# A change to a kernel

A Trainium2 kernel in raw Bass. Each change is traced through the code before it is run; then its result is given, and at the end why.

## The inputs

From the reference program:

~~~python
D_MODEL = 1024
BATCH = 1
SEQ = 256
DEPTH = 2
ATT_HEADS = 4
ATT_HEAD_DIM = 64
ATT_WIDTH = ATT_HEADS * ATT_HEAD_DIM
DILATED_PATTERNS = ((128, 1), (512, 4), (2048, 16))
POOL_WINDOWS = (2, 4, 8, 16)
POOL_GROUP_DIM = 64
POOL_WIDTH = len(POOL_WINDOWS) * POOL_GROUP_DIM
DN_HEADS = 4
DN_HEAD_DIM = 128
DN_WIDTH = DN_HEADS * DN_HEAD_DIM
DN_CONV = 4
DN_CHUNK = 64
MIX_WIDTH = ATT_WIDTH + POOL_WIDTH + DN_WIDTH
IN_SPLITS = (ATT_WIDTH, ATT_WIDTH, ATT_WIDTH, POOL_WIDTH,
             DN_WIDTH, DN_WIDTH, DN_WIDTH, DN_WIDTH, DN_HEADS, DN_HEADS)
IN_WIDTH = sum(IN_SPLITS)
D_FF = 2816
ROPE_THETA = 10000.0
EPS = 1e-6
kernel_name = "hybrid_dilated_pool_deltanet_macaron"
_drawn_inputs = setup_inputs
def setup_inputs(seed: int = 0) -> dict:
    key = jax.random.key(seed)
    ks = jax.random.split(key, 24)
    nrm = lambda kk, shape, fan_in: jax.random.normal(kk, shape, jnp.float32) * (fan_in ** -0.5)
    gain = lambda kk, shape: 1.0 + 0.05 * jax.random.normal(kk, shape, jnp.float32)
    L = DEPTH
    x = jax.random.normal(ks[0], (BATCH, SEQ, D_MODEL), jnp.float32)
    positions = jnp.broadcast_to(jnp.arange(SEQ, dtype=jnp.int32), (BATCH, SEQ))
    dt = jnp.exp(jax.random.uniform(ks[12], (L, DN_HEADS), jnp.float32,
                                    math.log(1e-3), math.log(1e-1)))
    dt_bias = dt + jnp.log(-jnp.expm1(-dt))
    a_log = jnp.log(jax.random.uniform(ks[11], (L, DN_HEADS), jnp.float32, 1.0, 16.0))
    return {
        "x": x,
        "positions": positions,
        "ffn1_norm": gain(ks[1], (L, D_MODEL)),
        "ffn1_w_gate": nrm(ks[2], (L, D_MODEL, D_FF), D_MODEL),
        "ffn1_w_up": nrm(ks[3], (L, D_MODEL, D_FF), D_MODEL),
        "ffn1_w_down": nrm(ks[4], (L, D_FF, D_MODEL), D_FF),
        "mix_norm": gain(ks[5], (L, D_MODEL)),
        "w_in": nrm(ks[6], (L, D_MODEL, IN_WIDTH), D_MODEL),
        "pool_w": nrm(ks[7], (L, len(POOL_WINDOWS), POOL_GROUP_DIM, POOL_GROUP_DIM), POOL_GROUP_DIM),
        "pool_scale": gain(ks[8], (L, POOL_WIDTH)),
        "dn_conv_w": nrm(ks[9], (L, DN_CONV, 3 * DN_WIDTH), DN_CONV),
        "dn_a_log": a_log,
        "dn_dt_bias": dt_bias,
        "dn_out_norm": gain(ks[13], (L, DN_HEAD_DIM)),
        "w_out": nrm(ks[14], (L, MIX_WIDTH, D_MODEL), MIX_WIDTH),
        "ffn2_norm": gain(ks[15], (L, D_MODEL)),
        "ffn2_w_gate": nrm(ks[16], (L, D_MODEL, D_FF), D_MODEL),
        "ffn2_w_up": nrm(ks[17], (L, D_MODEL, D_FF), D_MODEL),
        "ffn2_w_down": nrm(ks[18], (L, D_FF, D_MODEL), D_FF),
        "final_norm": gain(ks[19], (D_MODEL,)),
    }
def setup_inputs(seed=0):
    import zlib
    import numpy as np
    out = dict(_drawn_inputs(seed))
    spreads = {}
    factors = {}
    for name, (base, spread) in spreads.items():
        noise = np.random.default_rng([zlib.crc32(name.encode()), seed]).standard_normal(out[name].shape)
        drawn = base * np.exp(spread * noise) if base else spread * noise
        out[name] = jnp.asarray(drawn.astype(out[name].dtype))
    for name, factor in factors.items():
        out[name] = (out[name] * factor).astype(out[name].dtype)
    return out
~~~

## The kernel

This version passes the check below. Parts that the changes do not touch are left out, as marked.

~~~python
import math
from contextlib import ExitStack
import numpy as np
import concourse.bass as bass
from concourse import mybir
F32 = mybir.dt.float32
F32R = mybir.dt.float32r
I32 = mybir.dt.int32
ALU = mybir.AluOpType
ACT = mybir.ActivationFunctionType
AX = mybir.AxisListType
P = 128
D_MODEL = 1024
SEQ = 256
# ... lines 15 to 17 left out
HALVES = SEQ // P
KT = D_MODEL // P
# ... lines 20 to 25 left out
    layer, n = layer + n // 3, n % 3
# ... lines 27 to 34 left out
DN_HEADS = 4
DN_SCALE = 128 ** -0.5
TAPS = 4
UNITS = HALVES * DN_HEADS
# ... lines 39 to 41 left out
SLOTS = 6
OUT_PIECES = KT
OUT_ORDER = (2, 3, 0, 1, 4, 5, 6, 7)
POS_GATES, POS_QK, POS_V, POS_Z, POS_LATE, FIRST_OUT = 6, 7, 15, 19, 23, 25
ATT_EARLY = 6
ATT_BANKS = (0, 1, 2, 0, 1, 2, 2, 3)
MIX_SLOTS = [0, 1, 3, 4, 2, 5] * 3 + [0, 1, 3, 4, 2, 0, 1] + [5, 3, 4, 2, 0, 1, 5, 2]
MIX_PIECES = len(MIX_SLOTS)
assert MIX_PIECES == FIRST_OUT + OUT_PIECES
FFN_PIECES = 3 * TILES
LAYER_PIECES = 2 * FFN_PIECES + MIX_PIECES
MIX_BASE = FFN_PIECES
# ... lines 54 to 60 left out
def mix_occupant(i):
    for q in range(i - 1, -1, -1):
        if MIX_SLOTS[q] == MIX_SLOTS[i]:
            return q
# ... lines 65 to 75 stand in the diff
C_FIRST = C_ONES + P
# ... lines 77 to 83 stand in the diff
C_END = C_GATE + 2 * DN_HEADS
R_CONV = 0
# ... lines 86 to 88 left out
def constants():
    c = np.zeros((P, C_END), np.float32)
    r, k = np.arange(P)[:, None], np.arange(P)[None, :]
# ... lines 92 to 99 stand in the diff
        c[:, C_LEVEL + n * EVEN:C_LEVEL + (n + 1) * EVEN] = full.reshape(P, -1, 2, s)[:, :, 0, :].reshape(P, EVEN)
    c[:, C_GATE:C_GATE + GATES] = r % GATES == np.arange(GATES)[None, :]
    c[:, C_ONES:C_ONES + P] = 1.0
    for n, away in enumerate((0, P, 0)):
        d = away + r - k
        count = np.zeros_like(d)
# ... lines 106 to 111 left out
        at = C_POOL + g * (SEQ + P)
# ... lines 113 to 119 left out
    def __init__(self, sem, per_layer, start=0):
        self.sem, self.per_layer, self.start = sem, per_layer, start
    def at(self, layer, n):
        return self.sem, layer * self.per_layer + n + self.start
def build(nc, x, positions, ffn1_norm, ffn1_w_gate, ffn1_w_up, ffn1_w_down, mix_norm, w_in, pool_w,
# ... lines 125 to 127 left out
    with ctx:
        def sb(name, shape, dt=F32):
            return ctx.enter_context(nc.sbuf_tensor(name, shape, dt))
        def signal(name, per_layer=0, start=0):
            return Signal(ctx.enter_context(nc.semaphore(name)), per_layer, start)
        cst = sb("cst", [P, C_END])
        xr = sb("xr", [P, HALVES, D_MODEL])
        X = sb("X", [P, KT, 2, SEQ], F32R)
        Xh, Xl = X[:, :, 0, :], X[:, :, 1, :]
        raw = sb("raw", [P, SLOTS, D_MODEL])
        Wh = sb("Wh", [P, SLOTS, D_MODEL], F32R)
        Wl = sb("Wl", [P, SLOTS, D_MODEL], F32R)
# ... lines 140 to 171 left out
        dec = sb("dec", [P, UNITS, P])
        grow = sb("grow", [P, UNITS, P])
        arena_at = nc.sbuf_base
        arena = sb("arena", [P, 4 * UNITS * P])
        four = nc.alloc_sbuf_tensor_at("four", [P, 4, UNITS, P], F32, offset=arena_at)
        X0 = nc.alloc_sbuf_tensor_at("X0", [P, KT, 2, SEQ], F32R, offset=arena_at)
# ... lines 178 to 185 stand in the diff
        kT = sb("kT", [P, 2, SEQ])
        pr = sb("pr", [P, 2, 3 * P])
# ... lines 188 to 207 left out
        bank = [ctx.enter_context(nc.psum_tensor(f"bank{i}", [P, NW], F32)) for i in range(8)]
# ... lines 209 to 237 left out
        hi_cast = signal("hi_cast", LAYER_PIECES)
# ... lines 239 to 256 left out
        xs_hi = signal("xs_hi", 4)
        xs_lo = signal("xs_lo", 4)
# ... lines 259 to 277 left out
        proj = signal("proj", 16)
# ... lines 279 to 288 left out
        gates_proj = signal("gates_proj", 1)
# ... lines 290 to 300 left out
        diff_done = signal("diff_done", 2)
# ... lines 302 to 304 left out
        lt_seen = signal("lt_seen", 2)
        at_done = signal("at_done", 4)
# ... lines 307 to 314 stand in the diff
        pm_done = signal("pm_done", 2 * N_LEVELS)
        dd_done = signal("dd_done", 2 * N_LEVELS)
        dt_done = signal("dt_done", 2 * len(LEVELS))
        dt_edge = signal("dt_edge", 4)
# ... lines 319 to 345 left out
        att_in = signal("att_in", 8)
# ... lines 347 to 369 left out
        def cols(ap, layer, first, width=P):
            return ap[layer, :, bass.ds(first, width)].rearrange("(k p) c -> p k c", p=P)
        def piece(t, s):
            return t[:, s, :].rearrange("p (k c) -> p k c", k=KT)
        block = ctx.enter_context(nc.Block())
        @block.sync
        def _(sp):
            for c in range(HALVES):
                sp.dma_start(xr[:, c, :], x[0, c * P:(c + 1) * P, :]).then_inc(x_in[c].sem, 16)
            def load(layer, index, s, src, dst):
                sp.wait_ge(*lo_cast.at(layer, index - SLOTS + 1))
                sp.dma_start(dst, src).then_inc(landed[s].sem, 16)
# ... lines 382 to 388 left out
            def load_ffn(layer, f):
                if f == 1:
                    gate, up, down = FFN[f]
                    for s in (3, 4, 0, 1, 5, 2):
                        t, j = divmod(s, 3)
                        last = max(i for i in range(MIX_PIECES) if MIX_SLOTS[i] == s)
                        sp.wait_ge(*lo_cast.at(layer, MIX_BASE + last + 1))
                        src = (cols(gate, layer, t * P), cols(up, layer, t * P), down[layer, t * P:(t + 1) * P, :])[j]
                        sp.dma_start(raw[:, s, :] if j == 2 else piece(raw, s), src).then_inc(landed[s].sem, 16)
# ... lines 398 to 405 left out
            for layer in range(DEPTH):
                load_ffn(layer, 0)
                for i in range(MIX_PIECES):
                    s, q = MIX_SLOTS[i], mix_occupant(i)
                    sp.wait_ge(*lo_cast.at(layer, MIX_BASE + q + 1 if q >= 0
                                           else FFN_BASE[0] + FFN_PIECES - SLOTS + s + 1))
                    if i < FIRST_OUT:
# ... lines 413 to 417 left out
                        src = cols(w_in, layer, first, width)
                        dst = raw[:, s, 0:KT * width].rearrange("p (k c) -> p k c", k=KT)
                    else:
                        k = OUT_ORDER[i - FIRST_OUT]
                        src, dst = w_out[layer, k * P:(k + 1) * P, :], raw[:, s, :]
                    sp.dma_start(dst, src).then_inc(landed[s].sem, 16)
# ... lines 424 to 433 left out
        def _(pool):
# ... lines 435 to 497 left out
            pool.dma_start(cst[:, C_FIRST:], consts[:, C_FIRST:]).then_inc(masks_in.sem, 16)
            for layer in range(DEPTH):
                ffn(layer, 0)
                for p in range(KT // 2):
                    b = slice(2 * p, 2 * p + 2)
                    pool.wait_ge(*xs_hi.at(layer, p + 1))
                    nc.gpsimd.tensor_tensor(Xl[:, b, :], xs[:, b, :], Xh[:, b, :].bitcast(F32),
                                            ALU.subtract).then_inc(xs_lo.sem, 1)
# ... lines 506 to 513 stand in the diff
                                        ALU.mult).then_inc(tri_g.sem, 1)
                for c in range(HALVES):
                    pool.wait_ge(*lt_raw.at(layer, 2 * c + 2))
                    pool.sem_inc(lt_seen.sem, 1)
                    u = LT[:, 4 * c:4 * c + 4, :]
                    nc.gpsimd.affine_select(out=u, in_=u, compare_op=ALU.not_equal, fill=one, base=0,
# ... lines 520 to 540 left out
        def _(pe):
            for s, n in ((gates_done, 2), (ups_done, 2), (downs_done, 2)):
                pe.sem_inc(s.sem, n)
            def turn_norms():
                pe.wait_ge(norms_in.sem, 16 * 3)
                norms = 3 * DEPTH * KT
                nc.tensor.transpose(bank[7][:, 0:norms], nrm_rows, cst[0:norms, C_IDENT:C_IDENT + norms]).then_inc(
                    norms_turned.sem, 1)
            def turn_params():
                pe.wait_ge(rows_in.sem, 16 * 3)
                for l in range(DEPTH):
                    nc.tensor.transpose(bank[2][:, l * P:l * P + R_END], prm_rows[:, l, :],
                                        cst[0:R_END, C_IDENT:C_IDENT + R_END]).then_inc(prm_turned.sem, 1)
            def three(outp, lh, ll, rh, rl, start, stop):
                nc.tensor.matmul(outp, lh, rh, start=start, stop=False)
                nc.tensor.matmul(outp, lh, rl, start=False, stop=False)
                return nc.tensor.matmul(outp, ll, rh, start=False, stop=stop)
            def column_piece(outp, s, ready=None):
                for k in range(KT):
                    if ready is not None and k % 2 == 0:
                        ready(k // 2)
                    m = three(outp, piece(Wh, s)[:, k, :], piece(Wl, s)[:, k, :], Xh[:, k, :], Xl[:, k, :],
                              k == 0, k == KT - 1)
                return m
            def wide_piece(b, s, layer, index):
                pe.wait_ge(*hi_cast.at(layer, index + 1))
# ... lines 567 to 590 left out
            def first_pair(layer, f, between):
                n, T, base = 2 * f, f * TILES, FFN_BASE[f]
                def half(b, s, i, wait=False):
                    if i == 0:
                        pe.wait_ge(*hi_cast.at(layer, base + s + 1))
# ... lines 596 to 631 left out
            def att_part(layer, j, ks, ready=None):
# ... lines 633 to 635 left out
                s0, s1, t = MIX_SLOTS[pos], MIX_SLOTS[pos + 1], slice(c * P, (c + 1) * P)
                xh, xl = (X0h, X0l) if early else (Xh, Xl)
                pair = slice(s0, s1 + 1, s1 - s0)
# ... lines 639 to 646 left out
            def enter_mixer(layer):
                def ready(i):
                    block_ready(layer, 1, i)
                def split(pos):
                    pe.wait_ge(*lo_cast.at(layer, MIX_BASE + pos + 1))
# ... lines 652 to 738 left out
            def mixer(layer):
                def split(i):
                    pe.wait_ge(*lo_cast.at(layer, MIX_BASE + i + 1))
                pe.wait_ge(masks_in.sem, 16)
                enter_mixer(layer)
                for i in range(8):
                    split(POS_QK + i)
                    if i == 0:
                        pe.wait_ge(*att_read.at(layer, ATT_EARLY))
                    if i == 1:
                        pe.wait_ge(*gates_copied.at(layer, 1))
                    column_piece(bank[i][:, 0:SEQ], MIX_SLOTS[POS_QK + i],
                                 (lambda p: pe.wait_ge(*xs_lo.at(layer, p + 1))) if i == 0 else None).then_inc(proj.sem, 1)
                for h in range(2):
                    split(POS_V + h)
                    pe.wait_ge(*convd.at(layer, 2 + h))
                    column_piece(bank[1 + h][:, 0:SEQ], MIX_SLOTS[POS_V + h]).then_inc(proj.sem, 1)
# ... lines 756 to 770 left out
                for h in (2, 3):
# ... lines 772 to 778 left out
                    column_piece(bank[(5 + h) % 8][:, 0:SEQ], MIX_SLOTS[POS_V + h]).then_inc(proj.sem, 1)
                def z_piece(h):
                    split(POS_Z + h)
                    pe.wait_ge(*ln2.at(layer, 2 + h))
                    column_piece(bank[4 + h][:, 0:SEQ], MIX_SLOTS[POS_Z + h]).then_inc(proj.sem, 1)
# ... lines 784 to 795 left out
                for n in range(4):
# ... lines 797 to 806 left out
                    for j in range(2):
                        c, h = divmod(2 * n + j, DN_HEADS)
                        t = slice(c * P, (c + 1) * P)
# ... lines 810 to 819 stand in the diff
                    for h in range(DN_HEADS):
                        m = nc.tensor.transpose(bank[6 + c][:, h * P:(h + 1) * P], VT[:, h, c * P:(c + 1) * P], ident)
# ... lines 822 to 826 left out
                def turn_qk():
                    pe.wait_ge(*roped.at(layer, 4))
                    for j in range(2):
                        for c in range(HALVES):
                            for pair in range(2):
# ... lines 832 to 856 stand in the diff
                    if n == 0:
                        pe.wait_ge(*d0_done.at(layer, c + 1))
                        pe.wait_ge(*z_act.at(layer, c + 1))
# ... lines 860 to 867 stand in the diff
                def level_d(n, c):
                    pe.wait_ge(*pm_done.at(layer, 2 * n + c + 1))
                    if n == 0:
                        pe.wait_ge(*v_copied.at(layer, c + 1))
# ... lines 872 to 879 stand in the diff
                    pe.wait_ge(*d_done.at(layer, 6 + c + 1))
# ... lines 881 to 935 stand in the diff
                    b = bank[h % 2]
                    if h >= 2:
# ... lines 938 to 977 left out
                def out_quarter(pos, c, n):
                    s, k = MIX_SLOTS[FIRST_OUT + pos], OUT_ORDER[pos]
                    return three(acc[c][n][:, :], Xh[:, k, c * P:(c + 1) * P], Xl[:, k, c * P:(c + 1) * P],
                                 Wh[:, s, n * NW:(n + 1) * NW], Wl[:, s, n * NW:(n + 1) * NW],
                                 pos == 0, pos == KT - 1)
                def out_product(pos):
                    out_ready_for(pos)
                    for c in range(HALVES):
                        for n in range(2):
# ... lines 987 to 992 stand in the diff
                m.then_inc(vn_ps.sem, 1)
                scores(0)
                scores(1)
                pe.wait_ge(*att_read.at(layer, 8))
                for j in range(2):
                    for a in range(2):
                        g = 2 * j + a
                        at = C_POOL + g * (SEQ + P)
                        u = slice(768 + g * POOL_DIM, 768 + (g + 1) * POOL_DIM)
                        ob = bank[2 + j][a * POOL_DIM:(a + 1) * POOL_DIM, :]
                        nc.tensor.matmul(ob[:, 0:SEQ], big[:, 0, u], cst[:, at:at + SEQ], start=True, stop=False,
                                         skip_group_check=True)
                        m = nc.tensor.matmul(ob[:, P:SEQ], big[:, 1, u], cst[:, at + SEQ:at + SEQ + P],
# ... lines 1006 to 1011 stand in the diff
                m.then_inc(st_ps.sem, 1)
# ... lines 1013 to 1089 left out
        def _(act):
            def hi(s):
                return nc.scalar.activation(Wh[:, s, :], raw[:, s, :], ACT.Copy).then_inc(hi_cast.sem, 1)
            def hi_mix(layer, i):
                s = MIX_SLOTS[i]
                act.wait_ge(landed[s].sem, layer * landed[s].per_layer
                            + 16 * (SLOT_USES_FFN + MIX_SLOTS[:i].count(s) + 1))
                sig, n = mix_free(i)
                act.wait_ge(*sig.at(layer, n))
                if i == POS_GATES:
                    nc.scalar.activation(gate_weights[:, :, 0, :], gate_raw, ACT.Copy).then_inc(hi_cast.sem, 1)
                else:
                    hi(s)
# ... lines 1103 to 1120 left out
            def norm_final():
# ... lines 1122 to 1133 left out
                nc.scalar.activation(big[:, 1, 0:NW], big[:, 1, 0:NW], ACT.Copy, scale=stat[:, 1, 7:8]).then_inc(out_act.sem, 1)
                act.wait_ge(out_act.sem, 1)
                act.dma_start(out[0, P:SEQ, 0:NW], big[:, 1, 0:NW]).then_inc(out_written.sem, 16)
            def enter(layer, n):
# ... lines 1138 to 1142 left out
                def split(j):
                    k = SPLIT_ORDER[j]
                    if j % 4 >= 2:
                        act.wait_ge(*xl_done.at(layer, 8 * n + j - 1))
                    nc.scalar.activation((X0h if n == 1 else Xh)[:, k, :], xt(n, k), ACT.Copy,
                                         scale=nrm_all[:, n, layer, k:k + 1]).then_inc(xh_done.sem, 1)
# ... lines 1149 to 1177 left out
            def gate_low(layer, f, t, par):
# ... lines 1179 to 1181 left out
                nc.scalar.activation(low[:, 0, par, :], gbank[par][:, SEQ:], ACT.Copy).then_inc(glow_done.sem, 1)
# ... lines 1183 to 1186 left out
            def up_low(layer, f, t, par):
# ... lines 1188 to 1190 left out
                nc.scalar.activation(low[:, 1, par, :], ubank[par][:, SEQ:], ACT.Copy).then_inc(ulow_done.sem, 1)
            def hidden_high(layer, f, t, par):
# ... lines 1193 to 1195 left out
                nc.scalar.activation(aH[:, par, :], hid[:, par, :], ACT.Copy).then_inc(ah_done.sem, 1)
# ... lines 1197 to 1217 left out
            def last_step(layer, f, follow):
# ... lines 1219 to 1226 left out
                nc.scalar.activation(aH[:, 1, 0:P], hid[:, 1, 0:P], ACT.Copy).then_inc(half_ah.sem, 1)
                act.wait_ge(*mul_done.at(layer, (f + 1) * TILES))
                nc.scalar.activation(aH[:, 1, P:], hid[:, 1, P:], ACT.Copy).then_inc(ah_done.sem, 1)
# ... lines 1230 to 1239 left out
            def mixer(layer):
# ... lines 1241 to 1243 left out
                def conv_first(i):
                    col = R_CONV + 3 * 3 * DN_HEADS + tap_row(i)
                    act.wait_ge(*proj.at(layer, i + 1))
# ... lines 1247 to 1264 left out
                def z_silu(h):
                    act.wait_ge(*proj.at(layer, 13 + h))
                    nc.scalar.activation(SZ[:, h, :], bank[(4, 5, 2, 3)[h]][:, 0:SEQ],
                                         ACT.Silu).then_inc(z_act.sem, 1)
                def copy_half(j):
                    g, c = divmod(j, 2)
                    at = slice(2 * g * P, (2 * g + 2) * P)
                    act.wait_ge(*att_in.at(layer, j + 1))
                    src = bank[ATT_BANKS[j]][:, 0:2 * P]
                    if j < ATT_EARLY:
                        act.wait_ge(*rcol_done.at(layer, c + 1))
                        act.wait_ge(*ss_done.at(layer, 8))
                        op = nc.scalar.activation(big[:, c, at], src, ACT.Copy, scale=stat[:, c, 7:8])
                    else:
                        op = nc.scalar.activation(big[:, c, at], src, ACT.Copy)
                    op.then_inc(att_read.sem, 1)
                def scaled_high(p):
                    b = slice(2 * p, 2 * p + 2)
                    act.wait_ge(*xs_raw.at(layer, 2 * p + 2))
                    nc.scalar.activation(Xh[:, b, :], xs[:, b, :], ACT.Copy).then_inc(xs_hi.sem, 1)
# ... lines 1285 to 1288 left out
                copy_half(2)
                hi_mix(layer, 6)
                scaled_high(0)
                scaled_high(1)
                hi_mix(layer, 7)
# ... lines 1294 to 1302 stand in the diff
                act.wait_ge(*prm_set.at(layer, 1))
                for i in range(8):
                    hi_mix(layer, i + 12)
# ... lines 1306 to 1335 left out
                for c in range(HALVES):
                    act.wait_ge(*diff_done.at(layer, c + 1))
# ... lines 1338 to 1340 left out
                z_silu(0)
                z_silu(1)
                for i in range(8, 12):
                    conv_silu(i)
# ... lines 1345 to 1351 stand in the diff
                    nc.scalar.activation(V[:, 4 * c:4 * c + 4, :].rearrange("p u d -> p (u d)"), bank[6 + c][:, :],
                                         ACT.Copy).then_inc(v_copied.sem, 1)
                act.wait_ge(*k_turned.at(layer, 1))
                nc.scalar.activation(Kn.rearrange("p u d -> p (u d)"), bank[0][:, :], ACT.Copy).then_inc(k_copied.sem, 1)
                for n, s in enumerate(LEVELS):
# ... lines 1357 to 1383 stand in the diff
                    nc.scalar.activation(DT[0:HALF, 4 * c:4 * c + 4, HALF:],
                                         bank[6 + c][0:HALF, 0:4 * HALF].rearrange("p (u s) -> p u s", u=4),
                                         ACT.Copy).then_inc(dt_edge.sem, 1)
                copy_half(7)
                for j in range(2):
                    act.wait_ge(*qk_turned.at(layer, j + 1))
                    nc.scalar.activation((qT, kT)[j][:, :, :].rearrange("p a t -> p (a t)"), bank[j][:, :],
                                         ACT.Copy).then_inc(qk_copied.sem, 1)
# ... lines 1392 to 1411 left out
                def copy_weights(h):
                    act.wait_ge(*pr_turned.at(layer, h + 1))
                    nc.scalar.activation(prT[:, h % 2, :], bank[7][:, 0:3 * P], ACT.Copy).then_inc(pr_copied.sem, 1)
                act.wait_ge(*st_ps.at(layer, 1))
                nc.scalar.activation(St.rearrange("p u d -> p (u d)"), bank[7][:, :], ACT.Copy).then_inc(st_done.sem, 1)
# ... lines 1417 to 1419 left out
                nc.scalar.activation(O[:, 0:4, :].rearrange("p u d -> p (u d)"), bank[4][:, :],
                                     ACT.Copy).then_inc(o_done.sem, 1)
                for j in range(2):
                    act.wait_ge(*pool_ps.at(layer, j + 1))
                    nc.scalar.activation(pooled[:, j, :], bank[2 + j][:, 0:SEQ], ACT.Copy).then_inc(pool_copied.sem, 1)
# ... lines 1425 to 1437 left out
                nc.scalar.activation(Xh[:, 0, :], bank[4][:, 0:SEQ], ACT.Copy).then_inc(att_hi.sem, 1)
# ... lines 1439 to 1441 left out
                nc.scalar.activation(Xh[:, 1, :], bank[5][:, 0:SEQ], ACT.Copy).then_inc(att_hi.sem, 1)
                for c in range(HALVES):
                    act.wait_ge(*y_gated.at(layer, c + 1))
                    nc.scalar.activation(Xh[:, 4:8, c * P:(c + 1) * P], Yf[:, 4 * c:4 * c + 4, :],
                                         ACT.Copy).then_inc(y_hi.sem, 1)
                hi_mix(layer, 31)
                hi_mix(layer, 32)
            act.dma_start(cst[:, 0:C_FIRST], consts[:, 0:C_FIRST]).then_inc(consts_in.sem, 16)
# ... lines 1450 to 1479 left out
        def _(dve):
# ... lines 1481 to 1483 left out
            def lo_piece(layer, index, s):
                dve.wait_ge(*hi_cast.at(layer, index + 1))
                lo(s)
            def lo_mix(layer, i):
                lo_piece(layer, MIX_BASE + i, MIX_SLOTS[i])
            def lo_gates(layer):
                dve.wait_ge(*hi_cast.at(layer, MIX_BASE + POS_GATES + 1))
# ... lines 1491 to 1504 left out
            def enter(layer, n, update_quarter=None):
                def split(j):
                    k = SPLIT_ORDER[j]
                    dve.wait_ge(*xh_done.at(layer, 8 * n + j + 1))
                    h, l = (X0h, X0l) if n == 1 else (Xh, Xl)
                    nc.vector.scalar_tensor_tensor(l[:, k, :], xt(n, k), nrm_all[:, n, layer, k:k + 1],
                                                   h[:, k, :].bitcast(F32), ALU.mult, ALU.subtract).then_inc(xl_done.sem, 1)
# ... lines 1512 to 1593 left out
            def step(layer, f, t, par):
                s = 3 * (1 - par)
                def cast(j):
                    dve.wait_ge(*hi_cast.at(layer, t * 3 + (FFN_BASE[f] + 3 + j + 1)))
# ... lines 1598 to 1659 left out
            def mixer(layer):
                def conv_rest(i):
                    src = ([bank[b] for b in range(8)] + [bank[1], bank[2], bank[7], bank[0]])[i]
# ... lines 1663 to 1688 left out
                lo_mix(layer, 4)
                lo_mix(layer, 5)
                take_root(layer, 1)
                dve.wait_ge(*rb_done.at(layer, 2))
# ... lines 1693 to 1704 stand in the diff
                lo_mix(layer, 20)
                conv_rest(8)
                lo_mix(layer, 21)
# ... lines 1708 to 1744 left out
                for c in range(HALVES):
# ... lines 1746 to 1750 left out
                    op.then_inc(diff_done.sem, 1)
                dve.wait_ge(*eg_done.at(layer, 1))
                nc.vector.tensor_scalar(neg_e[:, 0:8], eg[:, 0:8], -1.0, None, ALU.mult).then_inc(neg_eg.sem, 1)
                def unit_gram(n):
# ... lines 1755 to 1758 left out
                    for j in range(2):
                        u = 2 * n + j
                        op = nc.vector.scalar_tensor_tensor(LT[:, u, :], b[:, j, 1, :], beta[:, u:u + 1], dec[:, u, :],
                                                            ALU.mult, ALU.mult)
                    op.then_inc(lt_raw.sem, 1)
                    nc.vector.tensor_tensor(aT[:, 2 * n:2 * n + 2, :], b[:, :, 0, :], dec[:, 2 * n:2 * n + 2, :],
                                            ALU.mult).then_inc(at_done.sem, 1)
# ... lines 1766 to 1783 stand in the diff
                        if n:
                            turn_blocks(n, c)
                        dve.wait_ge(*p_done.at(layer, 2 * n + c + 1))
                        nc.vector.tensor_tensor(PM[:, 4 * c:4 * c + 4, 0:EVEN],
                                                bank[4 + c][:, 0:4 * EVEN].rearrange("p (u t) -> p u t", u=4), mask,
                                                ALU.mult).then_inc(pm_done.sem, 1)
                    lo_mix(layer, POS_LATE + n)
# ... lines 1791 to 1809 stand in the diff
                    u = slice(4 * c, 4 * c + 4)
                    dve.wait_ge(*vn_ps.at(layer, c + 1))
                    nc.vector.tensor_tensor(Vn[:, u, :], bank[(4, 7)[c]][:, :].rearrange("p (u d) -> p u d", u=4),
                                            beta[:, u].unsqueeze(2).broadcast_to([P, 4, P]), ALU.mult).then_inc(vn_done.sem, 1)
# ... lines 1814 to 1864 left out
                nc.vector.tensor_tensor(QS, bank[6][:, :].rearrange("p (u d) -> p u d", u=4),
                                        eg[:, 4:8].unsqueeze(2).broadcast_to([P, 4, P]), ALU.mult).then_inc(qs_done.sem, 1)
# ... lines 1867 to 1874 left out
                for j in range(2):
                    dve.wait_ge(*pool_hi.at(layer, j + 1))
                    nc.vector.scalar_tensor_tensor(Xl[:, 2 + j, :], bank[2 + j][:, 0:SEQ],
                                                   prm[:, R_PSCALE + j:R_PSCALE + j + 1],
                                                   Xh[:, 2 + j, :].bitcast(F32), ALU.mult, ALU.subtract).then_inc(pool_lo.sem, 1)
# ... lines 1880 to 1899 left out
                for c in range(HALVES):
                    dve.wait_ge(*y_hi.at(layer, c + 1))
                    nc.vector.tensor_tensor(Xl[:, 4:8, c * P:(c + 1) * P], Yf[:, 4 * c:4 * c + 4, :],
                                            Xh[:, 4:8, c * P:(c + 1) * P].bitcast(F32), ALU.subtract).then_inc(y_lo.sem, 1)
# ... lines 1904 to 1968 left out
~~~

## The check

Each version is built for the chip and then run in the instruction-level simulator with its race detector on. The run must end, and the outputs must be finite and agree with the reference within bounds. A version can fail by a data race, a semaphore race, a deadlock, NaN or inf, wrong values, a read of memory that it has not written, or a refusal by the build. The simulator fills memory that was never written with NaN and refuses most reads of bytes that still belong to an earlier tile. The race detector takes semaphore waits and drains, with what follows from them, as order. Queue order serves between TensorE's matmuls and transposes, except in the row-tile case below; on another engine it does not order a compute instruction's write after an earlier compute instruction's read, whatever the distance. It also counts as data races, when nothing orders them, two engines on one PSUM bank and 32-partition quadrant, reads included; two matmuls from different row tiles of one tiling mode into one bank and quadrant; and two Pool instructions in which different Q7 cores both read or both write the same 16 partitions, the cores being counted from each operand's start partition. A wait on an engine's compute instruction covers its earlier compute instructions. Most reads of SBUF or PSUM bytes last written under another tensor's name are refused, padding included.

## Change 1, to the kernel above

~~~diff
--- before.py
+++ after.py
@@ -65,11 +65,13 @@
     return -1
 LN_EXP, SILU = "natural_log_exp_and_others", "silu_and_others"
 LEVELS = (2, 4, 8, 16)
+Z_LEVELS = 2
 N_LEVELS = len(LEVELS) + 2
-BLOCK = 32
-QUARTERS = [slice(BLOCK * i, BLOCK * (i + 1)) for i in range(P // BLOCK)]
-EVEN = BLOCK // 2
 HALF = P // 2
+BLOCKS = [slice(0, HALF), slice(HALF, P)]
+QUARTER = P // 4
+QUARTERS = [slice(QUARTER * i, QUARTER * (i + 1)) for i in range(4)]
+EVEN = HALF // 2
 C_IDENT = 0
 C_FREQ = C_IDENT + P
 C_ONES = C_FREQ + ATT_DIM // 2
@@ -77,7 +79,7 @@
 C_TRI = C_FIRST
 C_NEG = C_TRI + P
 C_PAIR = C_NEG + P
-C_LEVEL = C_PAIR + BLOCK
+C_LEVEL = C_PAIR + HALF
 C_ATT = C_LEVEL + EVEN * len(LEVELS)
 C_POOL = C_ATT + 3 * P
 C_GATE = C_POOL + len(POOL_WINDOWS) * (SEQ + P)
@@ -92,8 +94,8 @@
     c[:, C_IDENT:C_IDENT + P] = r == k
     c[:, C_TRI:C_TRI + P] = r <= k
     c[:, C_NEG:C_NEG + P] = np.where(r <= k, 0.0, -1e30)
-    q, e = r % BLOCK, np.arange(BLOCK)[None, :]
-    c[:, C_PAIR:C_PAIR + BLOCK] = np.where(q == e, 1.0, np.where((q % 2 == 0) & (e == q + 1), -1.0, 0.0))
+    q, e = r % HALF, np.arange(HALF)[None, :]
+    c[:, C_PAIR:C_PAIR + HALF] = np.where(q == e, 1.0, np.where((q % 2 == 0) & (e == q + 1), -1.0, 0.0))
     for n, s in enumerate(LEVELS):
         below = ((q // s) % 2 == 1) & (e // s == q // s - 1)
         full = np.where(q == e, 1.0, np.where(below, -1.0, 0.0))
@@ -178,8 +180,8 @@
         LT, aT, Dm, DT = (four[:, i, :, :] for i in range(4))
         X0h, X0l = X0[:, :, 0, :], X0[:, :, 1, :]
         PM = sb("PM", [P, UNITS, P])
-        D32 = sb("D32", [P, UNITS, BLOCK])
-        T32 = sb("T32", [P, UNITS, BLOCK])
+        D64 = sb("D64", [P, UNITS, HALF])
+        T64 = sb("T64", [P, UNITS, HALF])
         qkr = sb("qkr", [P, HALVES, 512])
         rtmp = VT[:, :, :].rearrange("p (c a) t -> p c (a t)", c=HALVES)
         qT = sb("qT", [P, 2, SEQ])
@@ -307,8 +309,7 @@
         lt_done = signal("lt_done", 2)
         dt0_done = signal("dt0_done", 1)
         cleared = signal("cleared", 1)
-        dm_joined = signal("dm_joined", 1)
-        dt_joined = signal("dt_joined", 1)
+        dt_joined = signal("dt_joined", 2)
         d0_done = signal("d0_done", 2)
         d_done = signal("d_done", 2 * N_LEVELS - 2)
         p_done = signal("p_done", 2 * N_LEVELS)
@@ -506,8 +507,8 @@
                 if layer == 0:
                     trig_tables()
                 pool.wait_ge(*gates_proj.at(layer, 1))
-                nc.gpsimd.memset(Dm[0:BLOCK, :, BLOCK:HALF], 0.0)
-                nc.gpsimd.memset(DT[:, :, :], 0.0).then_inc(cleared.sem, 1)
+                nc.gpsimd.memset(DT[HALF:, :, 0:HALF], 0.0).then_inc(cleared.sem, 1)
+                pool.wait_ge(*cleared.at(layer, 1))
                 pool.wait_ge(*gstep.at(layer, 16))
                 nc.gpsimd.tensor_tensor(grow[:, :, :], tri.unsqueeze(1).broadcast_to([P, UNITS, P]),
                                         ga[:, 9, 0:8].unsqueeze(2).broadcast_to([P, UNITS, P]),
@@ -810,10 +811,9 @@
                         m = nc.tensor.matmul(b[:, j * SEQ:(j + 1) * SEQ].rearrange("p (a t) -> p a t", a=2),
                                              QK[:, h, 1, t], QK[:, h, :, t], start=True, stop=True)
                     m.then_inc(gram.sem, 1)
-                for h in (2, 3):
-                    split(POS_Z + h)
-                    pe.wait_ge(*diff_done.at(layer, h - 1))
-                    column_piece(bank[h][:, 0:SEQ], MIX_SLOTS[POS_Z + h]).then_inc(proj.sem, 1)
+                split(POS_Z + 2)
+                pe.wait_ge(*diff_done.at(layer, 1))
+                column_piece(bank[2][:, 0:SEQ], MIX_SLOTS[POS_Z + 2]).then_inc(proj.sem, 1)
                 for c in range(HALVES):
                     pe.wait_ge(*conv_act.at(layer, 12))
                     pe.wait_ge(*at_done.at(layer, c + 1))
@@ -832,25 +832,26 @@
                                 m = nc.tensor.transpose(bank[j][:, pair * SEQ + c * P:pair * SEQ + (c + 1) * P],
                                                         qkr[:, c, j * 256 + pair * P:j * 256 + (pair + 1) * P], ident)
                         m.then_inc(qk_turned.sem, 1)
-                def late_of(j):
-                    c = j % 2
-                    s0, s1 = MIX_SLOTS[POS_LATE], MIX_SLOTS[POS_LATE + 1]
-                    return (bank[ATT_BANKS[j]][:, 0:2 * P].rearrange("p (s c) -> p s c", s=2),
-                            slice(c * P, (c + 1) * P), slice(s0, s1 + 1, s1 - s0))
-                def late_high(j, ks):
-                    out, t, pair = late_of(j)
-                    pe.wait_ge(*hi_cast.at(layer, MIX_BASE + POS_LATE + 2))
+                def z_part(ks):
+                    s = MIX_SLOTS[POS_Z + 3]
+                    split(POS_Z + 3)
+                    pe.wait_ge(*diff_done.at(layer, 2))
+                    for k in ks:
+                        m = three(bank[3][:, 0:SEQ], piece(Wh, s)[:, k, :], piece(Wl, s)[:, k, :], Xh[:, k, :], Xl[:, k, :],
+                                  k == 0, k == KT - 1)
+                    if ks[-1] == KT - 1:
+                        m.then_inc(proj.sem, 1)
+                def att_late(j, ks):
+                    s0, s1, t = MIX_SLOTS[POS_LATE], MIX_SLOTS[POS_LATE + 1], slice((j % 2) * P, (j % 2 + 1) * P)
+                    pair = slice(s0, s1 + 1, s1 - s0)
+                    out = bank[ATT_BANKS[j]][:, 0:2 * P].rearrange("p (s c) -> p s c", s=2)
+                    split(POS_LATE + 1)
                     pe.wait_ge(*z_act.at(layer, j - ATT_EARLY + 3))
                     for k in ks:
-                        w = Wh[:, pair, k * P:(k + 1) * P]
-                        nc.tensor.matmul(out, Xh[:, k, t], w, start=k == 0, stop=False)
-                        nc.tensor.matmul(out, Xl[:, k, t], w, start=False, stop=False)
-                def late_low(j, ks):
-                    out, t, pair = late_of(j)
-                    split(POS_LATE + 1)
-                    for k in ks:
-                        m = nc.tensor.matmul(out, Xh[:, k, t], Wl[:, pair, k * P:(k + 1) * P], start=False, stop=k == KT - 1)
-                    return m
+                        w = slice(k * P, (k + 1) * P)
+                        m = three(out, Xh[:, k, t], Xl[:, k, t], Wh[:, pair, w], Wl[:, pair, w], k == 0, k == KT - 1)
+                    if ks[-1] == KT - 1:
+                        m.then_inc(att_in.sem, 1)
                 def units(c):
                     return [(h, 4 * c + h) for h in range(DN_HEADS)]
                 def level_p(n, c):
@@ -860,8 +861,8 @@
                     else:
                         pe.wait_ge(*d_done.at(layer, 2 * (n - 1) + c + 1))
                     for h, u in units(c):
-                        for q in QUARTERS:
-                            even = D32[q, u, :].rearrange("p (n a s) -> p n a s", a=2, s=LEVELS[n])[:, :, 0, :]
+                        for q in BLOCKS:
+                            even = D64[q, u, :].rearrange("p (n a s) -> p n a s", a=2, s=LEVELS[n])[:, :, 0, :]
                             m = nc.tensor.matmul(bank[4 + c][q, h * EVEN:(h + 1) * EVEN], LT[q, u, q], even,
                                                  start=True, stop=True)
                     m.then_inc(p_done.sem, 1)
@@ -872,8 +873,8 @@
                     else:
                         pe.wait_ge(*dt_done.at(layer, 2 * (n - 1) + c + 1))
                     for h, u in units(c):
-                        for q in QUARTERS:
-                            m = nc.tensor.matmul(bank[6 + c][q, h * EVEN:(h + 1) * EVEN], T32[q, u, :], PM[q, u, 0:EVEN],
+                        for q in BLOCKS:
+                            m = nc.tensor.matmul(bank[6 + c][q, h * EVEN:(h + 1) * EVEN], T64[q, u, :], PM[q, u, 0:EVEN],
                                                  start=True, stop=True)
                     m.then_inc(dd_done.sem, 1)
                 def quarter_p(c):
@@ -881,55 +882,54 @@
                     for h, u in units(c):
                         for i in range(2):
                             even, odd = QUARTERS[2 * i], QUARTERS[2 * i + 1]
-                            m = nc.tensor.matmul(bank[4 + c][odd, h * BLOCK:(h + 1) * BLOCK], LT[even, u, odd], D32[even, u, :],
-                                                 start=True, stop=True)
+                            m = nc.tensor.matmul(bank[4 + c][odd, h * QUARTER:(h + 1) * QUARTER], LT[even, u, odd],
+                                                 D64[even, u, 0:QUARTER], start=True, stop=True)
                     m.then_inc(p_done.sem, 1)
                 def quarter_d(c):
                     pe.wait_ge(*pm_done.at(layer, 8 + c + 1))
                     pe.wait_ge(*dt_done.at(layer, 6 + c + 1))
                     q = QUARTERS
                     for h, u in units(c):
-                        at = slice(h * BLOCK, (h + 1) * BLOCK)
-                        nc.tensor.matmul(bank[6 + c][q[1], at], T32[q[1], u, :], PM[q[1], u, 0:BLOCK], start=True, stop=True)
-                        nc.tensor.matmul(bank[6 + c][q[0], at], PM[q[1], u, 0:BLOCK], T32[q[1], u, :], start=True, stop=True)
-                        m = nc.tensor.matmul(bank[6 + c][q[2], at], PM[q[3], u, 0:BLOCK], T32[q[3], u, :],
+                        at = slice(h * QUARTER, (h + 1) * QUARTER)
+                        nc.tensor.matmul(bank[6 + c][q[1], at], T64[q[1], u, QUARTER:], PM[q[1], u, 0:QUARTER], start=True, stop=True)
+                        nc.tensor.matmul(bank[6 + c][q[0], at], PM[q[1], u, 0:QUARTER], T64[q[1], u, QUARTER:], start=True, stop=True)
+                        m = nc.tensor.matmul(bank[6 + c][q[2], at], PM[q[3], u, 0:QUARTER], T64[q[3], u, QUARTER:],
                                              start=True, stop=True)
                     m.then_inc(dd_done.sem, 1)
                 def half_p(c):
                     pe.wait_ge(*d_done.at(layer, 8 + c + 1))
-                    pe.wait_ge(*dm_joined.at(layer, 1))
                     for h, u in units(c):
                         m = nc.tensor.matmul(bank[4 + c][HALF:, h * HALF:(h + 1) * HALF], LT[0:HALF, u, HALF:],
-                                             Dm[0:HALF, u, 0:HALF], start=True, stop=True)
+                                             D64[0:HALF, u, :], start=True, stop=True)
                     m.then_inc(p_done.sem, 1)
                 def half_d(c):
                     pe.wait_ge(*pm_done.at(layer, 10 + c + 1))
                     pe.wait_ge(*dt_edge.at(layer, c + 1))
-                    pe.wait_ge(*dt_joined.at(layer, 1))
                     for h, u in units(c):
                         m = nc.tensor.matmul(bank[6 + c][0:HALF, h * HALF:(h + 1) * HALF], PM[HALF:, u, 0:HALF],
-                                             DT[HALF:, u, HALF:], start=True, stop=True)
+                                             T64[HALF:, u, :], start=True, stop=True)
                     m.then_inc(dd_done.sem, 1)
                 for n in range(len(LEVELS)):
-                    j, k = ATT_EARLY + n // 2, 4 * (n % 2)
+                    fill = z_part if n < Z_LEVELS else (lambda ks: att_late(6, ks))
+                    k = 4 * (n % 2)
                     for c in range(HALVES):
                         level_p(n, c)
-                    late_high(j, range(k, k + 2))
+                    fill(range(k, k + 2))
                     for c in range(HALVES):
                         level_d(n, c)
-                    late_high(j, range(k + 2, k + 4))
+                    fill(range(k + 2, k + 4))
                 for c in range(HALVES):
                     quarter_p(c)
-                late_low(6, range(0, 4))
+                att_late(7, range(0, 2))
                 for c in range(HALVES):
                     quarter_d(c)
-                late_low(6, range(4, 8)).then_inc(att_in.sem, 1)
+                att_late(7, range(2, 4))
                 for c in range(HALVES):
                     half_p(c)
-                late_low(7, range(0, 4))
+                att_late(7, range(4, 6))
                 for c in range(HALVES):
                     half_d(c)
-                late_low(7, range(4, 8)).then_inc(att_in.sem, 1)
+                att_late(7, range(6, 8))
                 turn_qk()
                 def scores(h):
                     j, r = h // 2, (h % 2) * ATT_DIM
@@ -987,6 +987,7 @@
                             m = out_quarter(pos, c, n)
                     m.then_inc(out_used.sem, 1)
                 pe.wait_ge(*dt_edge.at(layer, 3))
+                pe.wait_ge(*dt_joined.at(layer, 1))
                 pe.wait_ge(*pm_done.at(layer, 2 * N_LEVELS))
                 for h in range(DN_HEADS):
                     m = nc.tensor.matmul(bank[4][:, h * P:(h + 1) * P], DT[:, h, :], V[:, h, :], start=True, stop=True)
@@ -1006,6 +1007,7 @@
                                              start=False, stop=True, skip_group_check=True)
                     m.then_inc(pool_ps.sem, 1)
                 pe.wait_ge(*dt_edge.at(layer, 4))
+                pe.wait_ge(*dt_joined.at(layer, 2))
                 pe.wait_ge(*vd_done.at(layer, 1))
                 for h in range(DN_HEADS):
                     m = nc.tensor.matmul(bank[7][:, h * P:(h + 1) * P], Kn[:, h, :], Vd[:, h, :], start=True, stop=True)
@@ -1294,9 +1296,9 @@
                 scaled_high(2)
                 scaled_high(3)
                 copy_half(3)
+                copy_half(4)
                 hi_mix(layer, 8)
                 hi_mix(layer, 9)
-                copy_half(4)
                 copy_half(5)
                 hi_mix(layer, 10)
                 hi_mix(layer, 11)
@@ -1345,7 +1347,6 @@
                 for i in (25, 26, 27):
                     hi_mix(layer, i)
                 z_silu(2)
-                z_silu(3)
                 for c in range(HALVES):
                     act.wait_ge(*v_turned.at(layer, c + 1))
                     act.wait_ge(*normed.at(layer, 4))
@@ -1357,27 +1358,23 @@
                     for c in range(HALVES):
                         act.wait_ge(*dd_done.at(layer, 2 * n + c + 1))
                         src = bank[6 + c][:, 0:4 * EVEN].rearrange("p (u n s) -> p u n s", u=4, s=s)
-                        even = D32[:, 4 * c:4 * c + 4, :].rearrange("p u (n a s) -> p u n a s", a=2, s=s)[:, :, :, 0, :]
+                        even = D64[:, 4 * c:4 * c + 4, :].rearrange("p u (n a s) -> p u n a s", a=2, s=s)[:, :, :, 0, :]
                         nc.scalar.activation(even, src, ACT.Copy).then_inc(d_done.sem, 1)
-                    if n == 0:
-                        hi_mix(layer, 28)
-                    if n == 1:
+                    if n == Z_LEVELS - 1:
+                        z_silu(3)
+                    if n == Z_LEVELS:
                         act.preload_act_table_set(LN_EXP)
-                act.wait_ge(*cleared.at(layer, 1))
-                act.wait_ge(*d_done.at(layer, 8))
-                nc.scalar.activation(Dm[QUARTERS[0], :, QUARTERS[0]], D32[QUARTERS[0], :, :], ACT.Copy)
-                nc.scalar.activation(Dm[QUARTERS[1], :, QUARTERS[1]], D32[QUARTERS[1], :, :],
-                                     ACT.Copy).then_inc(dm_joined.sem, 1)
+                hi_mix(layer, 28)
                 def edge(c):
                     return slice(4 * c, 4 * c + 4), bank[6 + c][:, 0:P].rearrange("p (u s) -> p u s", u=4)
                 for c in range(HALVES):
                     u, src = edge(c)
                     act.wait_ge(*dd_done.at(layer, 8 + c + 1))
-                    nc.scalar.activation(Dm[32:64, u, 0:32], src[32:64, :, :], ACT.Copy).then_inc(d_done.sem, 1)
+                    nc.scalar.activation(D64[32:64, u, 0:32], src[32:64, :, :], ACT.Copy).then_inc(d_done.sem, 1)
                 for c in range(HALVES):
                     u, src = edge(c)
-                    nc.scalar.activation(DT[0:32, u, 32:64], src[0:32, :, :], ACT.Copy)
-                    nc.scalar.activation(DT[64:96, u, 96:128], src[64:96, :, :], ACT.Copy).then_inc(dt_edge.sem, 1)
+                    nc.scalar.activation(T64[0:32, u, 32:64], src[0:32, :, :], ACT.Copy)
+                    nc.scalar.activation(T64[64:96, u, 32:64], src[64:96, :, :], ACT.Copy).then_inc(dt_edge.sem, 1)
                 copy_half(6)
                 for c in range(HALVES):
                     act.wait_ge(*dd_done.at(layer, 10 + c + 1))
@@ -1693,12 +1690,14 @@
                 for k in range(KT):
                     scaled(k)
                 lo_gates(layer)
-                for i in range(7, 12):
+                for i in range(7, 10):
                     lo_mix(layer, i)
                 dve.wait_ge(*gates_proj.at(layer, 1))
                 rows = rB[0:2 * GATES, :].unsqueeze(1).broadcast_to([2 * GATES, 2, SEQ])
                 nc.vector.tensor_tensor(gate_cols, bank[1][0:2 * GATES, :].rearrange("p (i t) -> p i t", i=2), rows,
                                         ALU.mult).then_inc(gates_copied.sem, 1)
+                for i in range(10, 12):
+                    lo_mix(layer, i)
                 for i in range(8):
                     lo_mix(layer, i + 12)
                     conv_rest(i)
@@ -1766,18 +1765,18 @@
                 for n in range(4):
                     unit_gram(n)
                 dve.wait_ge(*lt_done.at(layer, 2))
-                for q in QUARTERS:
-                    pair = cst[q, C_PAIR:C_PAIR + BLOCK].unsqueeze(1).broadcast_to([BLOCK, UNITS, BLOCK])
-                    op = nc.vector.tensor_tensor(T32[q, :, :], LT[q, :, q], pair, ALU.mult)
+                for q in BLOCKS:
+                    pair = cst[q, C_PAIR:C_PAIR + HALF].unsqueeze(1).broadcast_to([HALF, UNITS, HALF])
+                    op = nc.vector.tensor_tensor(T64[q, :, :], LT[q, :, q], pair, ALU.mult)
                 op.then_inc(dt0_done.sem, 1)
                 def flat(x, c):
                     return x[:, 4 * c:4 * c + 4, :].rearrange("p u d -> p (u d)")
                 dve.wait_ge(*dt0_done.at(layer, 1))
                 for c in range(HALVES):
-                    nc.vector.transpose(flat(D32, c), flat(T32, c)).then_inc(d0_done.sem, 1)
+                    nc.vector.transpose(flat(D64, c), flat(T64, c)).then_inc(d0_done.sem, 1)
                 def turn_blocks(n, c):
                     dve.wait_ge(*d_done.at(layer, 2 * (n - 1) + c + 1))
-                    nc.vector.transpose(flat(T32, c), flat(D32, c)).then_inc(dt_done.sem, 1)
+                    nc.vector.transpose(flat(T64, c), flat(D64, c)).then_inc(dt_done.sem, 1)
                 for n in range(len(LEVELS)):
                     mask = cst[:, C_LEVEL + n * EVEN:C_LEVEL + (n + 1) * EVEN].unsqueeze(1).broadcast_to([P, 4, EVEN])
                     for c in range(HALVES):
@@ -1791,19 +1790,21 @@
                 for c in range(HALVES):
                     turn_blocks(len(LEVELS), c)
                     dve.wait_ge(*p_done.at(layer, 8 + c + 1))
-                    nc.vector.tensor_scalar(PM[:, 4 * c:4 * c + 4, 0:BLOCK],
-                                            bank[4 + c][:, 0:4 * BLOCK].rearrange("p (u t) -> p u t", u=4), -1.0, None,
+                    nc.vector.tensor_scalar(PM[:, 4 * c:4 * c + 4, 0:QUARTER],
+                                            bank[4 + c][:, 0:4 * QUARTER].rearrange("p (u t) -> p u t", u=4), -1.0, None,
                                             ALU.mult).then_inc(pm_done.sem, 1)
-                dve.wait_ge(*cleared.at(layer, 1))
-                dve.wait_ge(*dt_done.at(layer, 8))
-                for q in QUARTERS:
-                    op = nc.vector.tensor_copy(DT[q, :, q], T32[q, :, :])
-                op.then_inc(dt_joined.sem, 1)
                 for c in range(HALVES):
                     dve.wait_ge(*p_done.at(layer, 10 + c + 1))
                     nc.vector.tensor_scalar(PM[HALF:, 4 * c:4 * c + 4, 0:HALF],
                                             bank[4 + c][HALF:, 0:4 * HALF].rearrange("p (u t) -> p u t", u=4), -1.0, None,
                                             ALU.mult).then_inc(pm_done.sem, 1)
+                dve.wait_ge(*cleared.at(layer, 1))
+                for c in range(HALVES):
+                    u = slice(4 * c, 4 * c + 4)
+                    dve.wait_ge(*dt_edge.at(layer, c + 1))
+                    for q in BLOCKS:
+                        op = nc.vector.tensor_copy(DT[q, u, q], T64[q, u, :])
+                    op.then_inc(dt_joined.sem, 1)
                 lo_mix(layer, 27)
                 lo_mix(layer, 28)
                 def new_values(c):
~~~

### Trace

1. Hunks in order.
- Constants: `BLOCK` 32 gives way to `BLOCKS` (two 64-row slices) and `QUARTER` 32; `EVEN` goes from 16 to 32; `C_PAIR` is 64 wide.
- `D32`/`T32` become `D64`/`T64`, shape [128, 8, 64].
- `dm_joined` removed; `dt_joined` counts 2 a layer.
- Pool: one memset, `DT[64:, :, 0:64]`, then a wait on `cleared`.
- PE: z piece 3 moves into `z_part` (bank 3, `proj`); `att_late` replaces `late_high`/`late_low` (banks 2, 3, `att_in`).
- PE: `level_p`/`level_d` use 64×64 blocks (banks 4 to 7); `quarter_*` and `half_*` read `D64`/`T64`; fills rescheduled; two `dt_joined` waits added.
- ACT: `copy_half(4)` earlier; `z_silu(3)` and `hi_mix(28)` later; `Dm` join removed; edges written to `D64`/`T64`.
- DVE: `gate_cols` ahead of `lo_mix` 10 and 11; pair mask and transposes 64 wide; `DT` join moved after the last `pm_done`.

2. Space. `D64`+`T64` grow 2×8×32×4 = 2048 bytes; `cst` grows (32 + 16×4)×4 = 384 bytes. The total cannot be formed. PSUM: 4×`EVEN` = 128 columns, inside a bank.

3. Do row tiles collide? `level_p` writes `bank[4+c][q]` from rows `q`: rows 0:64 reach quadrants 0 and 1, rows 64:128 reach quadrants 2 and 3, so they are disjoint. `quarter_p`: rows 0→quadrant 1, rows 64→quadrant 3. `quarter_d`: rows 32→quadrants 1 and 0, rows 96→quadrant 2. New pairing: `half_d` (64×64 mode, rows 64:128) writes bank 6+c quadrants 0 and 1, which `level_d` wrote from rows 0:64 in the same mode. `half_p` (rows 0:64) writes bank 4+c quadrants 2 and 3, which `level_p` wrote from rows 64:128. `half_p(c)` waits `d_done` 8+c+1, which follows `dd_done` 8+c+1, a PE increment that covers all earlier matmuls. `half_d` waits `pm_done` 10+c+1, following `p_done` from `half_p`. Both are ordered.

4. Does the 32×32 DVE transpose serve a 64-wide tile? The Trainium skill's "VectorE: DVE Perf Modes" states that each 32×32 block is transposed in place. The pair mask is nonzero only where e = q or q+1 with q even, so the off-diagonal 32-blocks of `T64` are `LT`×0 = 0, and their transposes are zero too. Diagonal blocks: partition quadrant 0 holds columns 0:32, quadrant 1 columns 32:64, each transposed correctly. Level masks for s ≤ 8 pair blocks inside one 32-block. For s = 16, q//16 = 1 pairs with e//16 = 0, and 3 with 2, still inside. The masked `PM` is zero across blocks, so `level_d` writes zeros there. The `LT[q,u,q]` cross block feeds only masked entries, and is a Gram product times `dec`, as `quarter_p` already reads.

5. Quarter indices. For i = 0, even = 0:32 and the diagonal block is columns 0:32, matching `D64[even, u, 0:QUARTER]`. For i = 1, even = 64:96, q = r%64 in 0:32, again columns 0:32. `T64[q[1], u, 32:]` and `T64[q[3], u, 32:]` are the odd diagonals. Edge writes: `D64[32:64,u,0:32]` is the lower block; `T64[0:32,u,32:64]` and `T64[64:96,u,32:64]` are the upper blocks, equal to the old `DT[0:32,32:64]` and `DT[64:96,96:128]`. `half_p` needs `D64[0:32,u,32:64]` zero: those columns hold the initial zero or masked zeros, so the dropped `Dm` memset is not needed.

6. Is the `D64` edge write ordered after readers? It waits `dd_done` 8+c+1. `quarter_d(c)` waited `dt_done` 6+c+1, the last `turn_blocks` of half c, which reads `D64`. PE's `quarter_p` reads are covered by the same PE increment. The `T64` edge writes follow on ACT after both `dd_done` waits (9, 10), so after `dt_done` 7 and 8 and after `quarter_d` reads. Their bank 6+c reads are on the same engine as the previous reads; `half_d` overwrites the bank only after `dt_edge` c+1. Closed.

7. Is `DT` fully written? Diagonal 64-blocks come from the join, `DT[64:, :, 0:64]` from the memset, `DT[0:64, u, 64:]` from ACT (`dt_edge` 3, 4). The join waits `cleared` and `dt_edge` c+1. PE reads units 0 to 3 after `dt_edge` 3 and `dt_joined` 1. The second wait, `dt_joined` 2, sits before the `Kn`/`Vd` matmuls; the later `DT` readers are left out. `DT` aliases `X0`: the memset follows `gates_proj`, and the join follows `cleared`. ACT lost its `cleared` wait, but its `DT` write follows `dd_done` 10+c+1, a PE increment later than every early `X0` read, and touches bytes the memset does not. `cleared` at 1 also orders the join behind the pool's write under the name `four`.

8. Pool neighbours. The memset starts at partition 64, so cores are counted differently from `grow`'s instruction, but the tensors differ and `pool.wait_ge(*cleared...)` stands between them.

9. Counts. `proj`: 8+2+2 pieces, z 0 and 1, z 2, then `z_part` increments once at ks[-1] = 7 (n = 1, second fill): 16. `att_in`: `att_late(6)` covers k 0 to 3 at n = 2 and 4 to 7 at n = 3, one increment; `att_late(7)` one: 8. `dt_joined` 2. `z_act` still 4.

10. Deadlock around `z_silu(3)`? ACT reaches it after `d_done` 4 and waits `proj` 16; `z_part(6,7)` needs only `lo_cast` for piece 22 and `diff_done` 2, both earlier. `att_late(6)` at n = 2 waits `lo_cast` through piece 24: DVE issues `lo_mix(23+n)` after level n masks, so 24 after n = 1, needing `hi_cast` only. It waits `z_act` 3, already met; `att_late(7)` waits `z_act` 4, issued after n = 1. No cycle.

11. `hi_mix(28)`. DVE `lo_mix(POS_LATE+n)` covers 23 to 26, not 28. Piece 28 uses slot 2, last held by piece 22, now consumed by `z_part`; moving the cast past the level loop fits. `mix_free` is left out. Its load waits `lo_cast` of piece 22, early. `lo_mix(28)` comes after the join. Pieces 25 to 27 use slots 5, 3, 4 (pieces 17, 20, 21): piece 21 is z 2, unchanged.

12. Banks 2 and 3. Bank 3: `z_part` writes after `diff_done` 2, as before; `z_silu(3)` reads after `proj` 16; `att_late(7)` writes after `z_act` 4; `copy_half(7)` waits `att_in` 8. Bank 2: `att_late(6)` after `z_act` 3, `copy_half(6)` after `att_in` 7. The groups interleave with starts in banks 4 to 7 only, so their written-bits survive. `level_p` at n = 0 keeps its `z_act` c+1 wait.

13. Early reorderings. `copy_half(4)` before `hi_mix` 8 needs `att_in` 5 from pieces below 6; `gate_cols` needs `gates_proj` from piece 6. Neither visibly needs pieces 8 to 11; the `enter_mixer` body is left out. `z_silu(3)` precedes the `LN_EXP` preload at n = 2.

14. Weighing. No printed line gives a fault. The riskiest new access is `half_d`/`half_p` writing banks from another row tile of the 64×64 mode, closed by the `pm_done` and `d_done` waits. Remaining doubt lies in SBUF space, `mix_free` and the unprinted early mixer. The forecast is a pass.

Verdict before the run: it passes the check (chance of passing: 77 in 100).

### Result

The version failed with a data race.

~~~text
RaceCondition: Serialization hazard (Pool instruction with Q7 core 4 writing SBUF partitions 64-79 then Pool instruction with Q7 core 0 writing SBUF partitions 64-79): the earlier instruction is Pool instruction #212 and engine Pool is only synchronized with Pool instructions through #208 when the current instruction issues; two Q7 cores both reading, or both writing, the same 16 SBUF partitions at the same time can corrupt data and hang the Pool engine (seen on trn2 hardware). Make the Pool engine wait for the earlier instruction's completion before it issues the current one.
Earlier instruction:
I-723 :  PL TensorTensor wait:S[xs_hi]>=8 out=[dt.float32r@X_set+3328:[[4096, 128], [512, 2], [1, 256]]] in=[dt.float32@early_set+1536:[[2560, 128], [1, 512]], dt.float32@X_set+3072:[[4096, 128], [512, 2], [1, 256]]] op=AluOpType.subtract  update:S[xs_lo]++1
Current instruction:
I-725 :  PL Memset wait:S[gates_proj]>=2 out=[dt.float32@four_49_set+265216:[[4096, 64], [128, 8], [1, 64]]] mode=Const constant=0  update:S[cleared]++1
~~~

## Trying a fix

The earlier instruction, `#212`, is the last `xs_lo` subtraction of layer 1: `xs_hi>=8` and offset 3328 = 6×512 + 256 give p = 3. It covers 128 partitions, so core 4 writes 64-79. The current one is the memset of `DT[HALF:, :, 0:HALF]`, 64 partitions counted from 64, so core 0 writes 64-79. Only `gates_proj` stands between them in layer 1, and Pool is synchronized through `#208`. The change's memset set this off; step 8 checked only its successor, `grow`, and different tensors do not help. A repair needs completion of `#212` before the memset: `xs_lo` at 4 supplies it, covering earlier Pool instructions. Clearing from partition 0 would overlap ACT's `DT` write, which no longer waits for `cleared`. The wait on `cleared` already closes the other side.

~~~diff
--- before.py
+++ after.py
@@ -508,4 +508,5 @@
                     trig_tables()
                 pool.wait_ge(*gates_proj.at(layer, 1))
+                pool.wait_ge(*xs_lo.at(layer, 4))
                 nc.gpsimd.memset(DT[HALF:, :, 0:HALF], 0.0).then_inc(cleared.sem, 1)
                 pool.wait_ge(*cleared.at(layer, 1))
~~~

`xs_lo` rises four times a layer, all ahead of the memset in Pool's order, so the target 4×layer + 4 is always reached and no deadlock follows. In layer 0 the left-out `trig_tables` stands in between; the message points to layer 1, so layer 0 was likely already clean. The stop came before layer 1's inversion, but layer 0 likely ran through the new levels. Remaining risk is wrong values or a later race in left-out code, so a pass is likely. Chance of passing: 80 in 100.

The patched version passed the check.

The pass confirms that a Pool wait on `xs_lo` cures the race, though the patched version was not run on a chip. It gives up only the overlap of the memset with the subtracts before it. The cause errs in "Clearing from partition 0 would overlap ACT's `DT` write": ACT writes columns 64 to 127, so clearing `DT[:, :, 0:HALF]` is another place to mend. What the try says of layer 0 guesses at the left-out `trig_tables`.

## Why change 1 failed

The deciding rule comes from the check and the message: two Pool instructions with no wait or explicit drain that covers the first one's completion race when different Q7 cores both read or both write the same 16 partitions, whatever the tensors. Here both write. Before the change both memsets started at partition 0, like the subtracts, so the core mappings agreed. The message says such overlap can corrupt data and hang the Pool engine, as seen on trn2 hardware.

The trace in hindsight. Step 8 went wrong: "The memset starts at partition 64, so cores are counted differently from `grow`'s instruction, but the tensors differ and `pool.wait_ge(*cleared...)` stands between them." It saw the shifted start and checked the following neighbour alone, although the four `Xl` subtracts are printed just before. The wait that the change added after the memset pointed at this hazard, guarded on one side only; the patched version guards the other side too.

"The tensors differ" closes nothing, since the rule concerns partitions and cores. Step 14's "No printed line gives a fault" is therefore false, and it named the wrong riskiest access. The counts in steps 2, 9 and 11 recount correctly. The trace named no fault at all.

To carry over. When a change moves a Pool operand's start partition, look at the Pool instructions before it and after it, on every layer. Where different Q7 cores would both read or both write the same 16 partitions in two of them, the later one needs a wait or an explicit drain that covers the earlier one's completion. Different tensors do not exempt the pair.
